# Reworked PE warm-up and filler matmuls in the start-up phase, with a zeroed weight buffer as their operand

A Trainium2 kernel in raw Bass, reviewed for correctness before it was run.

## The reference

~~~python
import jax
import jax.numpy as jnp
from jax import lax
import numpy as np
D_MODEL = 1024
BATCH = 1
SEQ = 256
DEPTH = 2
DEC_BATCH = 1
DEC_SEQ = 64
PAST_LEN = 256
CHUNK = 64
D_PLE = 256
N_ATT = (DEPTH + 1) // 2
N_REC = DEPTH // 2
HEAD_DIM = 64
FOX_HEADS = 8
Q_BLOCK = 128
SWA_HEADS = 8
SWA_KV_HEADS = 2
SWA_GROUP = SWA_HEADS // SWA_KV_HEADS
WINDOW = 128
WINDOW_CHUNKS = WINDOW // CHUNK
ML_HEADS = 4
ML_QK = 128
ML_V = 256
D_FF = 4096
CONV_W = 3
EPS = 1e-6
NEG = -1e30
ATT_SIZES = (FOX_HEADS * HEAD_DIM, FOX_HEADS * HEAD_DIM, FOX_HEADS * HEAD_DIM, FOX_HEADS, SWA_HEADS * HEAD_DIM, SWA_KV_HEADS * HEAD_DIM, SWA_KV_HEADS * HEAD_DIM)
REC_SIZES = (ML_HEADS * ML_QK, ML_HEADS * ML_QK, ML_HEADS * ML_V, ML_HEADS, ML_HEADS, ML_HEADS * ML_V)
ATT_IN = 3 * FOX_HEADS * HEAD_DIM + FOX_HEADS + SWA_HEADS * HEAD_DIM + 2 * SWA_KV_HEADS * HEAD_DIM
REC_IN = 2 * ML_HEADS * ML_QK + 2 * ML_HEADS * ML_V + 2 * ML_HEADS
ATT_OUT = (FOX_HEADS + SWA_HEADS) * HEAD_DIM
REC_OUT = ML_HEADS * ML_V
kernel_name = 'hybrid_fox_swa_mlstm_stream_step'
def rmsnorm(x, g):
    xf = x.astype(jnp.float32)
    y = xf * lax.rsqrt(jnp.mean(xf * xf, axis=-1, keepdims=True) + EPS)
    return (y * g.astype(jnp.float32)).astype(x.dtype)
def split_cols(z, sizes):
    idx, acc = [], 0
    for s in sizes[:-1]:
        acc += s
        idx.append(acc)
    return jnp.split(z, idx, axis=-1)
def fox_block(q, k, v, fq, fk, qpos, kpos):
    s = jnp.einsum('bqhd,bkhd->bhqk', q, k, preferred_element_type=jnp.float32) * (HEAD_DIM ** -0.5)
    s = s + (jnp.transpose(fq, (0, 2, 1))[..., :, None] - jnp.transpose(fk, (0, 2, 1))[..., None, :])
    s = jnp.where(kpos[None, :] <= qpos[:, None], s, NEG)
    w = jax.nn.softmax(s, axis=-1)
    return jnp.einsum('bhqk,bkhd->bqhd', w.astype(v.dtype), v)
def fox_prompt(q, k, v, logf):
    b, S, h, d = q.shape
    nb = S // Q_BLOCK
    F = jnp.cumsum(logf, axis=1)
    pos = jnp.arange(S)
    qb = jnp.swapaxes(q.reshape(b, nb, Q_BLOCK, h, d), 0, 1)
    fb = jnp.swapaxes(F.reshape(b, nb, Q_BLOCK, h), 0, 1)
    pb = pos.reshape(nb, Q_BLOCK)
    o = lax.map(lambda a: fox_block(a[0], k, v, a[1], F, a[2], pos), (qb, fb, pb))
    return jnp.swapaxes(o, 0, 1).reshape(b, S, h, d)
def fox_sample(q, k, v, logf, ck, cv, clogf):
    P, S = ck.shape[1], q.shape[1]
    k_all = jnp.concatenate([ck.astype(k.dtype), k], axis=1)
    v_all = jnp.concatenate([cv.astype(v.dtype), v], axis=1)
    F = jnp.cumsum(jnp.concatenate([clogf.astype(jnp.float32), logf], axis=1), axis=1)
    return fox_block(q, k_all, v_all, F[:, P:], F, P + jnp.arange(S), jnp.arange(P + S))
def sink_attend(q, k, v, sink, valid):
    s = jnp.einsum('bnqhgd,bnkhd->bnhgqk', q, k, preferred_element_type=jnp.float32) * (HEAD_DIM ** -0.5)
    s = jnp.where(valid[None, :, None, None, None, :], s, NEG)
    sk = sink.astype(jnp.float32)[None, None, :, :, None, None]
    m = jnp.maximum(jnp.max(s, axis=-1, keepdims=True), sk)
    e = jnp.exp(s - m)
    w = e / (jnp.sum(e, axis=-1, keepdims=True) + jnp.exp(sk - m))
    return jnp.einsum('bnhgqk,bnkhd->bnqhgd', w.astype(v.dtype), v)
def swa_prompt(q, k, v, sink):
    b, S = q.shape[:2]
    nc = S // CHUNK
    qc = q.reshape(b, nc, CHUNK, SWA_KV_HEADS, SWA_GROUP, HEAD_DIM)
    def band(a):
        ac = a.reshape(b, nc, CHUNK, SWA_KV_HEADS, HEAD_DIM)
        ap = jnp.pad(ac, ((0, 0), (WINDOW_CHUNKS, 0), (0, 0), (0, 0), (0, 0)))
        return jnp.concatenate([ap[:, j:j + nc] for j in range(WINDOW_CHUNKS + 1)], axis=2)
    key_chunk = jnp.arange(nc)[:, None] - WINDOW_CHUNKS + (jnp.arange((WINDOW_CHUNKS + 1) * CHUNK) // CHUNK)[None, :]
    o = sink_attend(qc, band(k), band(v), sink, key_chunk >= 0)
    return o.reshape(b, S, SWA_HEADS * HEAD_DIM)
def swa_sample(q, k, v, sink, ck, cv):
    b, S = q.shape[:2]
    rows = ck.shape[1]
    k_all = jnp.concatenate([ck.astype(k.dtype), k], axis=1)
    v_all = jnp.concatenate([cv.astype(v.dtype), v], axis=1)
    valid = jnp.ones((1, k_all.shape[1]), dtype=bool)
    o = sink_attend(q[:, None], k_all[:, None], v_all[:, None], sink, valid)
    return o.reshape(b, S, SWA_HEADS * HEAD_DIM), k_all[:, -rows:], v_all[:, -rows:]
def att_mixer(h, w_in, fox_fb, swa_sink, w_out, fox_cache, swa_cache):
    b, S, _ = h.shape
    qa, ka, va, fa, qb, kb, vb = split_cols(h @ w_in, ATT_SIZES)
    qa = qa.reshape(b, S, FOX_HEADS, HEAD_DIM)
    ka = ka.reshape(b, S, FOX_HEADS, HEAD_DIM)
    va = va.reshape(b, S, FOX_HEADS, HEAD_DIM)
    logf = jax.nn.log_sigmoid(fa.astype(jnp.float32) + fox_fb.astype(jnp.float32))
    qb = qb.reshape(b, S, SWA_KV_HEADS, SWA_GROUP, HEAD_DIM)
    kb = kb.reshape(b, S, SWA_KV_HEADS, HEAD_DIM)
    vb = vb.reshape(b, S, SWA_KV_HEADS, HEAD_DIM)
    sink = swa_sink.reshape(SWA_KV_HEADS, SWA_GROUP)
    if fox_cache is None:
        oa = fox_prompt(qa, ka, va, logf)
        ob = swa_prompt(qb, kb, vb, sink)
        rows = min(WINDOW, S)
        swa_state = (kb[:, S - rows:], vb[:, S - rows:])
    else:
        oa = fox_sample(qa, ka, va, logf, fox_cache[0], fox_cache[1], fox_cache[2])
        ob, sk, sv = swa_sample(qb, kb, vb, sink, swa_cache[0], swa_cache[1])
        swa_state = (sk, sv)
    out = jnp.concatenate([oa.reshape(b, S, FOX_HEADS * HEAD_DIM), ob], axis=-1) @ w_out
    return out, (ka, va, logf.astype(h.dtype)), swa_state
def mlstm_chunk(state, inp):
    C, n, m = state
    q, k, v, ig, lf = inp
    L = q.shape[1]
    bt = jnp.transpose(jnp.cumsum(lf, axis=1), (0, 2, 1))
    it = jnp.transpose(ig, (0, 2, 1))
    causal = jnp.tril(jnp.ones((L, L), dtype=bool))
    log_d = jnp.where(causal, bt[..., :, None] - bt[..., None, :] + it[..., None, :], NEG)
    log_s = bt + m[..., None]
    m_t = jnp.maximum(log_s, jnp.max(log_d, axis=-1))
    d = jnp.exp(log_d - m_t[..., None])
    s_dec = jnp.exp(log_s - m_t)
    w = jnp.einsum('blhk,bshk->bhls', q, k) * d
    num = jnp.einsum('bhls,bshv->blhv', w, v) + jnp.einsum('bhl,blhk,bhkv->blhv', s_dec, q, C)
    den = jnp.sum(w, axis=-1) + s_dec * jnp.einsum('blhk,bhk->bhl', q, n)
    den = jnp.maximum(jnp.abs(den), jnp.exp(-m_t))
    hh = num / jnp.transpose(den, (0, 2, 1))[..., None]
    m_new = m_t[..., -1]
    g = jnp.exp(bt[..., -1:] - bt + it - m_new[..., None])
    sc = jnp.exp(bt[..., -1] + m - m_new)
    C_new = sc[..., None, None] * C + jnp.einsum('bhs,bshk,bshv->bhkv', g, k, v)
    n_new = sc[..., None] * n + jnp.einsum('bhs,bshk->bhk', g, k)
    return (C_new, n_new, m_new), hh
def mlstm_mixer(h, w_in, ig_b, fg_b, norm_g, w_out, state):
    b, S, _ = h.shape
    f32 = jnp.float32
    q, k, v, ig, fg, og = split_cols(h @ w_in, REC_SIZES)
    q = q.reshape(b, S, ML_HEADS, ML_QK).astype(f32)
    k = k.reshape(b, S, ML_HEADS, ML_QK).astype(f32) * (ML_QK ** -0.5)
    v = v.reshape(b, S, ML_HEADS, ML_V).astype(f32)
    ig = ig.astype(f32) + ig_b.astype(f32)
    lf = jax.nn.log_sigmoid(fg.astype(f32) + fg_b.astype(f32))
    if state is None:
        nc = S // CHUNK
        def to_chunks(a):
            return jnp.swapaxes(a.reshape((b, nc, CHUNK) + a.shape[2:]), 0, 1)
        init = (jnp.zeros((b, ML_HEADS, ML_QK, ML_V), f32), jnp.zeros((b, ML_HEADS, ML_QK), f32), jnp.zeros((b, ML_HEADS), f32))
        new_state, hs = lax.scan(mlstm_chunk, init, (to_chunks(q), to_chunks(k), to_chunks(v), to_chunks(ig), to_chunks(lf)))
        hh = jnp.swapaxes(hs, 0, 1).reshape(b, S, ML_HEADS, ML_V)
    else:
        st = (state[0].astype(f32), state[1].astype(f32), state[2].astype(f32))
        new_state, hh = mlstm_chunk(st, (q, k, v, ig, lf))
    hh = rmsnorm(hh, norm_g.reshape(ML_HEADS, ML_V)).reshape(b, S, REC_OUT)
    out = (jax.nn.sigmoid(og.astype(f32)) * hh).astype(h.dtype) @ w_out
    return out, (new_state[0].astype(h.dtype), new_state[1].astype(h.dtype), new_state[2].astype(h.dtype))
def conv_ffn(h, w_up, conv_w, conv_b, w_down, conv_state):
    b, S, _ = h.shape
    g, u = jnp.split(h @ w_up, 2, axis=-1)
    hist = jnp.zeros((b, CONV_W - 1, D_FF), g.dtype) if conv_state is None else conv_state.astype(g.dtype)
    gp = jnp.concatenate([hist, g], axis=1)
    gc = conv_b
    for j in range(CONV_W):
        gc = gc + gp[:, j:j + S] * conv_w[j]
    y = (jax.nn.gelu(gc) * u) @ w_down
    return y, gp[:, S:]
def trunk(x, pe, prm, fox_cache, swa_cache, ml_state, conv_state):
    fox_new, swa_new, ml_new, conv_new = [], [], [], []
    for i in range(DEPTH):
        h = rmsnorm(x, prm['ln_mix_pre'][i])
        if i % 2 == 0:
            a = i // 2
            fc = None if fox_cache is None else (fox_cache[0][a], fox_cache[1][a], fox_cache[2][a])
            sc = None if swa_cache is None else (swa_cache[0][a], swa_cache[1][a])
            mix, fs, ss = att_mixer(h, prm['w_att_in'][a], prm['fox_fb'][a], prm['swa_sink'][a], prm['w_att_out'][a], fc, sc)
            fox_new.append(fs)
            swa_new.append(ss)
        else:
            r = i // 2
            st = None if ml_state is None else (ml_state[0][r], ml_state[1][r], ml_state[2][r])
            mix, ms = mlstm_mixer(h, prm['w_rec_in'][r], prm['rec_ig_b'][r], prm['rec_fg_b'][r], prm['rec_norm'][r], prm['w_rec_out'][r], st)
            ml_new.append(ms)
        x = x + rmsnorm(mix, prm['ln_mix_post'][i])
        cst = None if conv_state is None else conv_state[i]
        f, cs = conv_ffn(rmsnorm(x, prm['ln_ffn_pre'][i]), prm['w_ffn_up'][i], prm['ffn_conv_w'][i], prm['ffn_conv_b'][i], prm['w_ffn_down'][i], cst)
        conv_new.append(cs)
        x = x + rmsnorm(f, prm['ln_ffn_post'][i])
        x = x + jax.nn.sigmoid(x @ prm['w_ple_gate'][i]) * (pe[i] @ prm['w_ple'][i])
    def stack(states):
        return tuple(jnp.stack(list(parts)) for parts in zip(*states))
    return x, stack(fox_new), stack(swa_new), stack(ml_new), jnp.stack(conv_new)
def setup_inputs(seed: int = 0) -> dict:
    key = jax.random.key(seed)
    ks = iter(jax.random.split(key, 40))
    def nrm(shape, scale):
        return scale * jax.random.normal(next(ks), shape, jnp.float32)
    swa_rows = min(WINDOW, PAST_LEN)
    return {
        'x_prompt': nrm((BATCH, SEQ, D_MODEL), 1.0),
        'x_sample': nrm((DEC_BATCH, DEC_SEQ, D_MODEL), 1.0),
        'p_prompt': nrm((DEPTH, BATCH, SEQ, D_PLE), 1.0),
        'p_sample': nrm((DEPTH, DEC_BATCH, DEC_SEQ, D_PLE), 1.0),
        'cache_fox_k': nrm((N_ATT, DEC_BATCH, PAST_LEN, FOX_HEADS, HEAD_DIM), 1.0),
        'cache_fox_v': nrm((N_ATT, DEC_BATCH, PAST_LEN, FOX_HEADS, HEAD_DIM), 1.0),
        'cache_fox_logf': jax.nn.log_sigmoid(3.0 + nrm((N_ATT, DEC_BATCH, PAST_LEN, FOX_HEADS), 0.5)),
        'cache_swa_k': nrm((N_ATT, DEC_BATCH, swa_rows, SWA_KV_HEADS, HEAD_DIM), 1.0),
        'cache_swa_v': nrm((N_ATT, DEC_BATCH, swa_rows, SWA_KV_HEADS, HEAD_DIM), 1.0),
        'state_mlstm_c': nrm((N_REC, DEC_BATCH, ML_HEADS, ML_QK, ML_V), 0.1),
        'state_mlstm_n': nrm((N_REC, DEC_BATCH, ML_HEADS, ML_QK), 0.5),
        'state_mlstm_m': nrm((N_REC, DEC_BATCH, ML_HEADS), 1.0),
        'state_ffn_conv': nrm((DEPTH, DEC_BATCH, CONV_W - 1, D_FF), 1.0),
        'ln_mix_pre': 1.0 + nrm((DEPTH, D_MODEL), 0.02),
        'ln_mix_post': 1.0 + nrm((DEPTH, D_MODEL), 0.02),
        'ln_ffn_pre': 1.0 + nrm((DEPTH, D_MODEL), 0.02),
        'ln_ffn_post': 1.0 + nrm((DEPTH, D_MODEL), 0.02),
        'w_att_in': nrm((N_ATT, D_MODEL, ATT_IN), D_MODEL ** -0.5),
        'fox_fb': 2.0 + nrm((N_ATT, FOX_HEADS), 0.5),
        'swa_sink': nrm((N_ATT, SWA_HEADS), 0.5),
        'w_att_out': nrm((N_ATT, ATT_OUT, D_MODEL), ATT_OUT ** -0.5),
        'w_rec_in': nrm((N_REC, D_MODEL, REC_IN), D_MODEL ** -0.5),
        'rec_ig_b': nrm((N_REC, ML_HEADS), 0.1),
        'rec_fg_b': 3.0 + nrm((N_REC, ML_HEADS), 0.5),
        'rec_norm': 1.0 + nrm((N_REC, REC_OUT), 0.02),
        'w_rec_out': nrm((N_REC, REC_OUT, D_MODEL), REC_OUT ** -0.5),
        'w_ffn_up': nrm((DEPTH, D_MODEL, 2 * D_FF), D_MODEL ** -0.5),
        'ffn_conv_w': nrm((DEPTH, CONV_W, D_FF), CONV_W ** -0.5),
        'ffn_conv_b': nrm((DEPTH, D_FF), 0.02),
        'w_ffn_down': nrm((DEPTH, D_FF, D_MODEL), D_FF ** -0.5),
        'w_ple': nrm((DEPTH, D_PLE, D_MODEL), D_PLE ** -0.5),
        'w_ple_gate': nrm((DEPTH, D_MODEL, D_MODEL), D_MODEL ** -0.5),
    }
def reference(x_prompt, x_sample, p_prompt, p_sample, cache_fox_k, cache_fox_v, cache_fox_logf, cache_swa_k, cache_swa_v, state_mlstm_c, state_mlstm_n, state_mlstm_m, state_ffn_conv, ln_mix_pre, ln_mix_post, ln_ffn_pre, ln_ffn_post, w_att_in, fox_fb, swa_sink, w_att_out, w_rec_in, rec_ig_b, rec_fg_b, rec_norm, w_rec_out, w_ffn_up, ffn_conv_w, ffn_conv_b, w_ffn_down, w_ple, w_ple_gate):
    prm = {
        'ln_mix_pre': ln_mix_pre, 'ln_mix_post': ln_mix_post, 'ln_ffn_pre': ln_ffn_pre, 'ln_ffn_post': ln_ffn_post,
        'w_att_in': w_att_in, 'fox_fb': fox_fb, 'swa_sink': swa_sink, 'w_att_out': w_att_out,
        'w_rec_in': w_rec_in, 'rec_ig_b': rec_ig_b, 'rec_fg_b': rec_fg_b, 'rec_norm': rec_norm, 'w_rec_out': w_rec_out,
        'w_ffn_up': w_ffn_up, 'ffn_conv_w': ffn_conv_w, 'ffn_conv_b': ffn_conv_b, 'w_ffn_down': w_ffn_down,
        'w_ple': w_ple, 'w_ple_gate': w_ple_gate,
    }
    y_prompt, p_fox, p_swa, p_ml, p_conv = trunk(x_prompt, p_prompt, prm, None, None, None, None)
    y_sample, s_fox, s_swa, s_ml, s_conv = trunk(
        x_sample, p_sample, prm,
        (cache_fox_k, cache_fox_v, cache_fox_logf),
        (cache_swa_k, cache_swa_v),
        (state_mlstm_c, state_mlstm_n, state_mlstm_m),
        state_ffn_conv)
    return (y_prompt, y_sample,
            p_fox[0], p_fox[1], p_fox[2], p_swa[0], p_swa[1], p_ml[0], p_ml[1], p_ml[2], p_conv,
            s_fox[0], s_fox[1], s_fox[2], s_swa[0], s_swa[1], s_ml[0], s_ml[1], s_ml[2], s_conv)
_drawn_inputs = setup_inputs
def setup_inputs(seed=0):
    import zlib
    import numpy as np
    out = dict(_drawn_inputs(seed))
    spreads = {}
    factors = {'cache_fox_logf': 3.061, 'ln_ffn_post': 2.853, 'swa_sink': 8.0, 'rec_norm': 5.449}
    for name, (base, spread) in spreads.items():
        noise = np.random.default_rng([zlib.crc32(name.encode()), seed]).standard_normal(out[name].shape)
        drawn = base * np.exp(spread * noise) if base else spread * noise
        out[name] = jnp.asarray(drawn.astype(out[name].dtype))
    for name, factor in factors.items():
        out[name] = (out[name] * factor).astype(out[name].dtype)
    return out
~~~

## The kernel before

This version passed the check below.

Parts that the change does not touch are left out, as marked.

~~~python
from contextlib import ExitStack
import concourse.bass as bass
from concourse import mybir
ACT = mybir.ActivationFunctionType
ALU = mybir.AluOpType
F32 = mybir.dt.float32
F32R = mybir.dt.float32r
X = mybir.AxisListType.X
P = 128
D = 1024
KT = D // P
TP, TS = 256, 64
T = TP + TS
FF = 4096
FT = FF // P
PAST = 256
HD = 64
NH = 8
MH, DK, DV = 4, 128, 256
EPS = 1e-6
NEG = -1e30
R = 4
TOK = [(0, 128), (128, 128), (256, 64)]
TURNED = [(slice(0, P), slice(0, P)), (slice(P, TP), slice(0, P)), (slice(T - P, T), slice(TS, P))]
ATT_COLS = [2056, 2184] + [1544 + P * p for p in range(4)] + [512 * j + P * p for p in range(4) for j in range(3)]
REC_UNITS = ([("q", h) for h in range(4)] + [("k", h) for h in range(4)] + [("v", j) for j in range(4)] + [("og", 0), ("og", 1), ("v", 4), ("v", 5)]
             + [("og", 2), ("og", 3), ("v", 6), ("v", 7)] + [("og", j) for j in range(4, 8)])
REC_COLS = [{"q": 0, "k": 512, "v": 1024, "og": 2056}[kind] + P * j for kind, j in REC_UNITS]
REC_AT = {unit: i for i, unit in enumerate(REC_UNITS)}
# ... lines 30 to 34 left out
N_UNITS = at
AHEAD = 3
FIRST = 2
WARM = 16
K_ORDER = [4, 5, 6, 7, 0, 1, 2, 3]
# ... lines 40 to 99 left out
GROUPS = {key: n for n, key in enumerate(group_order())}
# ... lines 101 to 117 left out
BANKS, PREVIOUS = group_banks()
NORMS = {f"{stage}{l}": 4 * l + i for l in range(2) for i, stage in enumerate(("mixpre", "mixpost", "ffnpre", "ffnpost"))}
DIRECT = 3
ADDED = {stage: range(DIRECT + 1 if stage.startswith("ffnpre") else 1, KT - 1) for stage in NORMS}
# ... lines 122 to 125 left out
def encoder_step(nc, I, O):
    ctx = ExitStack()
    with ctx:
        def sb(name, shape, dt=F32):
            return ctx.enter_context(nc.sbuf_tensor(name, shape, dt))
        made = {}
        def sem(name):
            if name not in made:
                made[name] = ctx.enter_context(nc.semaphore(name))
            return made[name]
        ARENA = 2 * FT * T * 4
# ... lines 137 to 139 left out
        FH = nc_at("hidden_hi", [P, FT, T], F32R, offset=base)
        FL = nc_at("hidden_lo", [P, FT, T], F32R, offset=base + FT * T * 4)
        scr0 = base + 8 * T * 4
        scr1 = base + FT * T * 4 + 24 * T * 4
        OH, OL = FH[:, 0:8, :], FL[:, 24:32, :]
# ... lines 145 to 186 left out
        QB = scratch("QB", [P, 8, P])
        MFox = scratch("MFox", [P, 384])
        MSwa = scratch("MSwa", [P, 256])
        MS = scratch("MS", [P, T])
# ... lines 191 to 204 left out
        MT = scratch("MT", [P, 448])
        C = scratch("C", [P, MH, DV + 1])
        Y = scratch("Y", [P, 2, 3, DV])
        wide = scratch("wide", [P, KT, 100], F32R)
        NM = scratch("NM", [P, T], F32R)
        selM = scratch("selM", [P, MH], F32R)
        G = scratch("G", [P, T])
# ... lines 212 to 234 left out
        PC = sb("PC", [P, 2, P])
        NC = sb("NC", [P, 2, P])
# ... lines 237 to 252 left out
        bank = [ctx.enter_context(nc.psum_tensor(f"bank{i}", [P, 512], F32)) for i in range(8)]
# ... lines 254 to 262 left out
        READ = {}
# ... lines 264 to 377 left out
        def _(pool):
# ... lines 379 to 381 left out
            def link(ins):
                n[0] += 1
                ins.then_inc(ch, 1)
                pool.wait_ge(ch, n[0])
            link(g.memset(ident[:], 0.0))
            link(g.affine_select(out=ident[:], in_=ident[:], compare_op=ALU.not_equal, fill=1.0, base=0,
                                 pattern=[[-1, P]], channel_multiplier=1))
            g.memset(mark[:], 0.0)
            g.memset(cst[:, 2:5], -0.5)
            link(g.memset(cst[:, 1:2], 1.0))
            g.memset(ones[:], 1.0).then_inc(sem("const"), 1)
            link(g.memset(MFox[:], 0.0))
            link(g.affine_select(out=MFox[:, 256:384], in_=MFox[:, 256:384], compare_op=ALU.is_ge, fill=NEG, base=0,
# ... lines 395 to 425 left out
            pool.dma_start(kcache[:], I["cache_fox_k"][0, 0].rearrange("(t p) h d -> p t (h d)", p=P)).then_inc(ld_cache, 16)
            pool.dma_start(bcol[:, 0:1], I["fox_fb"].rearrange("a h -> h a"), allow_slow_non_contiguous=True).then_inc(sem("ld_bias"), 16)
            pool.dma_start(bcol[0:4, 1:2], I["rec_ig_b"].rearrange("a h -> h a"), allow_slow_non_contiguous=True).then_inc(sem("ld_bias"), 16)
            pool.dma_start(bcol[0:4, 2:3], I["rec_fg_b"].rearrange("a h -> h a"), allow_slow_non_contiguous=True).then_inc(sem("ld_bias"), 16)
            pool.dma_start(bcol[0:4, 3:4], I["state_mlstm_m"][0].rearrange("a h -> h a"), allow_slow_non_contiguous=True).then_inc(sem("ld_bias"), 16)
            pool.dma_start(prow[0:96, 1, :], I["ffn_conv_w"][1].rearrange("t (j c) -> (t j) c", c=P)).then_inc(par, 16)
            pool.dma_start(prow[96:128, 1, :], I["ffn_conv_b"][1].rearrange("(j c) -> j c", c=P)).then_inc(par, 16)
# ... lines 433 to 439 left out
            n_st = [0]
            def store(dst, src, short_rows=False):
                pool.dma_start(dst, src, allow_slow_non_contiguous=short_rows).then_inc(st, 16)
                n_st[0] += 1
            for l in range(2):
# ... lines 445 to 469 left out
                else:
# ... lines 471 to 475 left out
                    pool.dma_start(C[:, :, DV:DV + 1], I["state_mlstm_n"][0, 0].rearrange("h (k a) -> k h a", a=1),
                                   allow_slow_non_contiguous=True).then_inc(sem("ld_state"), 16)
                    pool.dma_start(m0[:], I["state_mlstm_m"][0].to_broadcast([P, MH])).then_inc(sem("ld_state"), 16)
                    g.memset(NM[:].bitcast(F32), 0.0)
# ... lines 480 to 507 left out
                    store(O["s_ml_c"][0, 0].rearrange("h k v -> k h v"), C[:, :, 0:DV])
                    store(O["s_ml_n"][0, 0].rearrange("h (k a) -> k h a", a=1), C[:, :, DV:DV + 1], True)
                    store(O["p_ml_m"][0].rearrange("a h -> h a"), G[32:36, TP - 1:TP], True)
                    store(O["s_ml_m"][0].rearrange("a h -> h a"), G[32:36, T - 1:T], True)
                add_squares(pool, g, f"mixpost{l}")
                inverse_rms(f"mixpost{l}")
# ... lines 514 to 523 left out
                else:
                    pool.wait_ge(sem("Cp"), MH)
                    store(O["p_ml_c"][0, 0].rearrange("h k v -> k h v"), Cp[:, :, 0:DV])
                    store(O["p_ml_n"][0, 0].rearrange("h (k a) -> k h a", a=1), Cp[:, :, DV:DV + 1], True)
                def ffn_round(it):
                    for s in range(2):
# ... lines 530 to 548 left out
        def _(pe):
            mmul = nc.tensor.matmul
            trans = nc.tensor.transpose
            def block3(u, k, out, rh, rl, first, last, end):
                a, b = wh[:, u % R, k * P:(k + 1) * P], wl[:, u % R, k * P:(k + 1) * P]
                mmul(out, a, rh[:, k, :], start=first, stop=False)
                mmul(out, a, rl[:, k, :], start=False, stop=False)
                m = mmul(out, b, rh[:, k, :], start=False, stop=last)
                if end:
                    m.then_inc(unit_used, 1)
            def unit(u, out, rh, rl, first=True, last=True, hook=None, it=0, ks=range(8)):
                if 0 in ks:
                    pe.wait_ge(lo_ready, it + (u + 1))
# ... lines 562 to 565 left out
            def ahead(us, gs, rh, rl, hi_wait, lo_wait, summed=None):
                for k in range(8):
# ... lines 568 to 570 left out
                        tile_sums(k - 2, k == 2)
                    for u, gi in zip(us, gs):
                        if k == 0:
                            bank_free(pe, gi)
                            pe.wait_ge(lo_ready, u + 1)
                        for w in (wh, wl):
                            mmul(gbank(gi)[:, 0:T], w[:, u % R, k * P:(k + 1) * P], rh[:, k, :], start=w is wh and k == 0, stop=False)
                    lo_wait(k)
                    for u, gi in zip(us, gs):
                        m = mmul(gbank(gi)[:, 0:T], wh[:, u % R, k * P:(k + 1) * P], rl[:, k, :], start=False, stop=k == 7)
                        if k == 7:
                            m.then_inc(unit_used, 1)
            def prenorm_waits(stage):
                return [lambda k: pe.wait_ge(sem("h_hi"), eights(stage, k)), lambda k: pe.wait_ge(sem("h_lo"), eights(stage, k))]
            def tile_sums(j, first, last=False):
                for t, c in enumerate((0, P, T - P)):
                    m = mmul(bank[4][:, t:t + 1], sqb[:, j, c:c + P], ones[:, 0:1], start=first and t == 0, stop=last, skip_group_check=True)
                if last:
                    m.then_inc(sem("sq_sum"), 1)
            def stats(stage):
                base = ADDED[stage][0] - 1
                pe.wait_ge(sem("sq_added"), added(stage, len(ADDED[stage])))
                tile_sums(base, base == 0)
                pe.wait_ge(sem("sq"), 8 * NORMS[stage] + KT)
                tile_sums(KT - 1, False, True)
            def spread_rms(stage):
                pe.wait_ge(sem("rcol"), NORMS[stage] + 1)
                for t, (t0, n) in enumerate(TOK):
                    m = mmul(bank[5][:, t0:t0 + n], rcol[:, t:t + 1].to_broadcast([P, P]), ident[:, P - n:P], start=True, stop=True)
                m.then_inc(sem("rms_rows"), 1)
            def rms_at(stage, at):
                return lambda k: spread_rms(stage) if k == at else None
            def turn_rows(gi, n_rows, src, col):
                for t in range(3):
                    m = trans(gbank(gi)[:, t * P:(t + 1) * P], src(t)[:, col * P:(col + 1) * P], ident[:])
                m.then_inc(done(gi), 1)
            pe.wait_ge(sem("const"), 1)
            pe.wait_ge(sem("const_step"), 3)
            pe.wait_ge(sem("pads"), 2)
            def parameters(i):
                l, rows = i // 2, (prow, nrow)[i % 2]
                n = (P, 96 + 8 * l)[i % 2]
                gi = gid("par", i)
                bank_free(pe, gi)
                trans(gbank(gi)[:, 0:n], rows[0:n, l, :], ident[0:n, 0:n]).then_inc(done(gi), 1)
            for i in range(WARM):
                mmul(bank[7][:, 0:P], ones[:], ident[:], start=True, stop=True)
            pe.wait_ge(sem("ld_x"), 48)
            for j in range(KT):
                gi = gid("x", j)
                bank_free(pe, gi)
                turn_rows(gi, T, lambda t: xtok[:, t, :], j)
                if j == 1:
                    pe.wait_ge(sem("ld_norms0"), 16 * 5)
                    parameters(1)
                if j >= 3:
                    for i in range(3):
                        mmul(bank[7][:, 0:P], ones[:], ident[:], start=True, stop=True)
            def narrow(l):
                gi = gid(f"narrow{l}", 0)
                bank_free(pe, gi)
                if l:
                    pe.wait_ge(sem("wide"), 1)
                else:
                    pe.wait_ge(sem("narrow_split"), 1)
                weights = wide if l else wide0
                out = gbank(gi)[0:weights.shape[2], 0:T]
                for k in range(KT):
                    mmul(out, weights[:, k, :], hH[:, k, :], start=k == 0, stop=False)
                    m = mmul(out, weights[:, k, :], hL[:, k, :], start=False, stop=k == KT - 1)
                m.then_inc(done(gi), 1)
            def in_unit(l, i, hook=None, ks=range(8)):
                gi = gid(f"in{l}", i)
                if 0 in ks:
                    bank_free(pe, gi)
                unit(UNITS[f"in{l}"] + i, gbank(gi)[:, 0:T], hH, hL, hook=hook, ks=ks)
            def out_block(l, i, at):
                gi, u = gid(f"out{l}", i), UNITS[f"out{l}"] + i
                pe.wait_ge(sem(f"o_lo{l}"), at + 1)
                if at == 0:
                    bank_free(pe, gi)
                    pe.wait_ge(lo_ready, u + 1)
                block3(u, K_ORDER[at] if l == 0 else at, gbank(gi)[:, 0:T], OH, OL, at == 0, at == 7, at == 7)
            def out_blocks(l, at):
                for i in range(2):
                    out_block(l, i, at)
            def input_attention():
                ahead([UNITS["in0"] + i for i in range(FIRST)], [gid("in0", i) for i in range(FIRST)], hH, hL,
                      *prenorm_waits("mixpre0"))
                in_unit(0, 2, lambda k: stats("mixpre0") if k == 5 else None)
                in_unit(0, 3, rms_at("mixpre0", 6))
                for name, i in attention_events():
                    if name == "u":
                        in_unit(0, i)
                    elif name == "par":
                        if i == 0:
                            pe.wait_ge(sem("ld_par0"), 16 * 2)
                        if i == 2:
                            pe.wait_ge(sem("ld_par1"), 16 * 8)
                        parameters(i)
                    elif name == "pe":
                        if i == 0:
                            pe.wait_ge(sem("ld_pe"), 64)
# ... lines 674 to 696 left out
            def turn_cache(j):
# ... lines 698 to 703 left out
                for t in range(2 if j < 4 else 1):
                    m = trans(gbank(gi)[:, t * P:(t + 1) * P], kcache[:, t, j * P:(j + 1) * P] if j < 4 else kcs[:], ident[:])
                m.then_inc(done(gi), 1)
            def turn_forget():
# ... lines 708 to 710 left out
                for t, (t0, n) in enumerate(TOK):
                    trans(gbank(gi)[0:n, t * 8:t * 8 + 8], lfz[0][:, t0:t0 + n], ident[0:8, 0:8])
                for t in range(2):
                    m = trans(gbank(gi)[0:8, 64 + t * P:64 + (t + 1) * P], clf[:, t, :], ident[:])
                m.then_inc(done(gi), 1)
            def turn_tok(name, i):
# ... lines 717 to 720 left out
                for t, (tokens, _) in enumerate(TURNED):
                    m = trans(gbank(gi)[:, t * P:(t + 1) * P], src[:, tokens], ident[:])
                m.then_inc(done(gi), 1)
            def scores(s):
# ... lines 725 to 742 left out
                if fox:
                    for t in range(2):
                        for half in range(2):
                            hf, h = 64 * half, 2 * p + half
                            mmul(bank[4 + half][:, t * P:t * P + (t + 1) * P], selR[hf:hf + 40, h:h + 1].to_broadcast([40, P]),
                                 FrowR[hf:hf + 40, 0:(t + 1) * P], start=t == 0, stop=False, skip_group_check=True)
                    mmul(bank[6][:, 0:T], selS[:, 2 * p:2 * p + 2, :].rearrange("p a b -> p (a b)"), FrowR[0:40, TP:TP + T],
                         start=True, stop=False, skip_group_check=True)
                for t in range(2):
                    for half in range(2):
                        hf = 64 * half
                        m = mmul(bank[4 + half][:, t * P:t * P + (t + 1) * P], q[hf:hf + 64, t * P:(t + 1) * P], k[hf:hf + 64, 0:(t + 1) * P],
                                 start=not fox and t == 0, stop=True, skip_group_check=True)
                        if t:
                            m.then_inc(sem("s_done"), 1)
                pe.wait_ge(sem("queries"), 2 * s + 2)
                mmul(bank[6][:, 0:w], QB[:, s, :], kc, start=not fox, stop=True, skip_group_check=True)
                mmul(bank[6][:, w:w + TS], QB[:, s, :], k[:, TP:T], start=False, stop=True, skip_group_check=True).then_inc(sem("s_done"), 1)
            def turn_weights(s):
                b = s % 2
                for half in range(2):
# ... lines 764 to 766 left out
                    for i, c in enumerate((0, P, 2 * P)):
                        m = trans(gbank(gi)[:, i * P:(i + 1) * P], S_sb[:, b, 384 * half + c:384 * half + c + P], ident[:])
                    m.then_inc(done(gi), 1)
                gi = gid("pt_s", s)
# ... lines 771 to 773 left out
                for i in range(n):
                    trans(gbank(gi)[:, i * P:(i + 1) * P], S_sb[:, b, 768 + i * P:768 + (i + 1) * P], ident[:])
                trans(gbank(gi)[:, n * P:(n + 1) * P], S_sb[:, b, 768 + n * P - 64:768 + n * P + 64], ident[:]).then_inc(done(gi), 1)
            def values(s):
                fox, p = s > 3, s % 4
# ... lines 779 to 784 left out
                V = Vtok if fox else Stok
                for t in range(2):
                    for half in range(2):
                        hf, W = 64 * half, (PTe, PTo)[half]
                        mmul(gbank(gi)[hf:hf + 64, t * P:TP], V[:, t, c[half]:c[half] + 64], W[:, 2 * t * P:2 * t * P + (2 - t) * P],
                             start=t == 0, stop=t == 1)
                pe.wait_ge(sem("pt_s"), s + 1)
# ... lines 792 to 794 left out
                for i in range(n + 1):
                    for half in range(2):
# ... lines 797 to 799 left out
                        else:
                            v = vcache[:, i, c[half]:c[half] + 64] if fox else vcs[:, c[half] - P:c[half] - P + 64]
                        m = mmul(gbank(gi)[hf:hf + 64, TP:T], v, PTs[:, i * P + hf:i * P + hf + 64], start=i == 0, stop=i == n)
                m.then_inc(done(gi), 1)
            def prompt_state(h):
# ... lines 805 to 808 left out
                for t in range(2):
                    m = mmul(gbank(gi)[:, 0:DV + 1], Kg[:, h, t, :], Vaug[:, h, t, :], start=t == 0, stop=t == 1)
                m.then_inc(done(gi), 1)
            def input_recurrent():
                for e in recurrent_events():
# ... lines 814 to 823 left out
                    elif name == "out":
                        out_blocks(1, a[0])
                    elif name == "rows":
                        gi = gid("rows")
                        bank_free(pe, gi)
                        pe.wait_ge(sem("rows_ready"), 1)
                        for t, (tokens, _) in enumerate(TURNED):
                            m = trans(gbank(gi)[:, t * P:(t + 1) * P], G[:, tokens], ident[:])
                        m.then_inc(done(gi), 1)
                    elif name == "spread":
# ... lines 834 to 837 left out
                        pe.wait_ge(sem("sel_M"), 1)
                        mmul(gbank(gi)[:, 0:T], selM[:, h:h + 1].to_broadcast([P, P]), NM[:], start=True, stop=True).then_inc(done(gi), 1)
                    elif name == "W":
                        h = a[0]
# ... lines 842 to 844 left out
                        b, q, k = gbank(gi), mix[:, h, :], mix[:, 4 + h, :]
                        mmul(b[:, 0:TP], k[:, 0:P], q[:, 0:TP], start=True, stop=True)
                        mmul(b[:, TP:TP + P], k[:, P:TP], q[:, P:TP], start=True, stop=True)
                        mmul(b[:, 384:448], k[:, T - P:T], q[:, TP:T], start=True, stop=True).then_inc(done(gi), 1)
                    elif name == "ktok":
                        h = a[0]
# ... lines 851 to 853 left out
                        for t, (tokens, _) in enumerate(TURNED):
                            m = trans(gbank(gi)[:, t * P:(t + 1) * P], mix[:, 4 + h, tokens], ident[:])
                        m.then_inc(done(gi), 1)
                    elif name == "vtok":
                        h = a[0]
                        pe.wait_ge(sem("in_read1"), REC_AT["v", 2 * h + 1] + 1)
                        for i, tiles in enumerate(((0, 1), (2,))):
                            gi = gid("vtok", 2 * h + i)
                            bank_free(pe, gi)
                            for c, t in enumerate(tiles):
                                for v in range(2):
                                    m = trans(gbank(gi)[:, c * DV + v * P:c * DV + (v + 1) * P], sqb[:, 2 * h + v, TURNED[t][0]], ident[:])
                            m.then_inc(done(gi), 1)
                    elif name == "Y":
# ... lines 868 to 875 left out
                        for t in range(3):
# ... lines 877 to 881 left out
                            for i, (weights, values) in enumerate(terms[t]):
                                m = mmul(gbank(gi)[:, 0:DV + 1], weights, values, start=i == 0, stop=i == len(terms[t]) - 1)
                            m.then_inc(done(gi), 1)
                    elif name == "Cs":
# ... lines 886 to 888 left out
                        pe.wait_ge(sem("Kg"), h + 1)
                        mmul(gbank(gi)[:, 0:DV + 1], Kg[:, h, 2, :], Vaug[:, h, 2, :], start=True, stop=True).then_inc(done(gi), 1)
                    elif name == "heads":
                        h = a[0]
                        pe.wait_ge(sem("Yn"), 3 * h + 3)
                        for v in range(2):
                            gi = gid("heads", 2 * h + v)
                            bank_free(pe, gi)
                            for t in (0, 2, 1):
                                m = trans(gbank(gi)[:, TURNED[t][0]], Y[:, h % 2, t, v * P:(v + 1) * P], ident[:])
                            m.then_inc(done(gi), 1)
            for l in range(2):
# ... lines 901 to 957 left out
                for i in range(8):
# ... lines 959 to 963 left out
                    if i == 0:
                        gi = gid(f"cs{l}", 0)
                        bank_free(pe, gi)
                        trans(gbank(gi)[:, 0:P], cs[:].rearrange("p a j -> p (a j)"), ident[:]).then_inc(done(gi), 1)
                stats(f"ffnpost{l}")
                ple_blocks(4, 6)
# ... lines 970 to 1000 left out
        def _(act):
            A = nc.scalar.activation
# ... lines 1003 to 1103 left out
            def input_recurrent():
# ... lines 1105 to 1109 left out
                A(selM[0:4, :], ident[0:4, 0:4], ACT.Copy)
                A(selM[32:36, :], ident[0:4, 0:4], ACT.Copy).then_inc(sem("sel_M"), 1)
                for e in recurrent_events():
                    name, a = e[0], e[1:]
                    if name == "unit":
# ... lines 1115 to 1125 left out
                        if kind == "og":
                            act.wait_ge(sem("in_read1"), i + 1)
                            A(sig[:, j, :], sig[:, j, :], ACT.Sigmoid).then_inc(sem("og"), 1)
                    elif name == "rows":
                        act.wait_ge(sem("rows_read"), 1)
                        A(tokG[:, 0:2, 32:36], tokG[:, 0:2, 32:36], ACT.Exp, scale=-1.0)
# ... lines 1132 to 1138 left out
                    elif name == "spread":
# ... lines 1140 to 1145 left out
                        for t, (c, w) in enumerate(((0, TP), (TP, P), (384, TS))):
                            rows = TURNED[t][1]
                            ins = A(Dm[rows, h, c:c + w], Dm[rows, h, c:c + w], ACT.Exp, bias=tokG[rows, t, h:h + 1])
                        ins.then_inc(sem("D"), 1)
                    elif name == "ktok":
# ... lines 1151 to 1154 left out
                        for t, last in enumerate((TP - 1, 383, 447)):
                            rows = TURNED[t][1]
                            ins = A(Kg[rows, h, t, :], gbank(gi)[rows, t * P:(t + 1) * P], ACT.Copy, scale=Dm[rows, h, last:last + 1])
                        ins.then_inc(sem("Kg"), 1)
                    elif name == "vtok":
# ... lines 1160 to 1166 left out
                    elif name == "Y":
# ... lines 1168 to 1170 left out
                        for t in range(3):
                            rows = TURNED[t][1]
                            gi = gid("Y", 3 * h + t)
                            bank_full(act, gi)
                            A(Y[rows, h % 2, t, :], gbank(gi)[rows, 0:DV], ACT.Square, accum_out=yf["ss"][rows, h % 2, t:t + 1]).then_inc(sem("Yss"), 1)
                    elif name == "heads":
                        for v in range(2):
# ... lines 1178 to 1181 left out
            for l in range(2):
# ... lines 1183 to 1222 left out
                u0 = UNITS[f"up{l}"]
                def ffn_round(it, first=False):
                    A(mark[:], mark[:], ACT.Gelu_apprx_tanh)
                    if first:
                        hi(u0 + R)
                        hi(u0 + 1 + R)
                    for s in range(2):
# ... lines 1230 to 1240 left out
                        A(FH[:, bass.ds(j, 1), :].rearrange("p a t -> p (a t)"), fb[:, s, :], ACT.Copy).then_inc(sem(f"f_hi{l}"), 1)
                ffn_round(0, True)
                with act.Fori(1, FT // 2) as it:
                    ffn_round(it)
# ... lines 1245 to 1283 left out
        def _(dve):
            V = nc.vector
            def lo(u, it=None):
# ... lines 1287 to 1290 left out
                else:
                    dve.wait_ge(hi_ready, it * 4 + (u + 1))
                V.tensor_tensor(wl[:, u % R, :], raw[:, u % R, :], wh[:, u % R, :].bitcast(F32), ALU.subtract).then_inc(lo_ready, 1)
            def prenorm_lo(stage, l, j, col):
                dve.wait_ge(sem("h_hi"), eights(stage, j))
                V.scalar_tensor_tensor(out=hL[:, j, :], in0=xT[:, j, :], scalar=NC[:, l, col + j:col + j + 1],
                                       in1=hH[:, j, :].bitcast(F32), op0=ALU.mult, op1=ALU.subtract).then_inc(sem("h_lo"), 1)
            def mean_square(stage):
                dve.wait_ge(sem("sq_sum"), NORMS[stage] + 1)
                V.tensor_scalar(ms[:], bank[4][:, 0:3], 1.0 / D, EPS, ALU.mult, ALU.add).then_inc(sem("ms"), 1)
            def rms_rows(stage):
                dve.wait_ge(sem("rms_rows"), NORMS[stage] + 1)
                V.tensor_copy(rstd[:], bank[5][:, 0:T]).then_inc(sem("rstd"), 1)
                dve.wait_ge(sem("rstd"), NORMS[stage] // 2 + 1)
            def postnorm(stage, low, lag, between):
# ... lines 1306 to 1309 left out
                for j in range(KT):
                    V.tensor_tensor(mix[:, j, :], mix[:, j, :], bank[5][:, 0:T], ALU.mult).then_inc(sem("post_vector"), 1)
                    dve.wait_ge(sem("post_vector"), k0 + j + 1)
                    V.tensor_tensor(xT[:, j, :], xT[:, j, :], mix[:, j, :], ALU.add).then_inc(sem("x_vector"), 1)
# ... lines 1314 to 1319 left out
                lo(between[KT])
            def scaled(l, i, dst, rows=slice(0, P), factor=None, src_rows=None, last=True, name=None):
                sr = src_rows or rows
                src = gbank(gid(name or f"in{l}", i))[sr, 0:T]
                if factor is None:
# ... lines 1325 to 1351 left out
                    scaled(0, i, mix[:, 2 + i, :], factor=HD ** -0.5)
                elif kind == 0:
                    scaled(0, i, mix[:, p, :], factor=HD ** -0.5)
                else:
                    scaled(0, i, (kT, sqb)[kind - 1][:, p, :])
            def scores_moved(s):
                fox, b = s > 3, s % 2
                if s >= 2:
                    bank_full(dve, gid("pt_s", s - 2))
                if s == 0:
                    dve.wait_ge(sem("const2"), 1)
                    dve.wait_ge(sem("sinks"), 3)
                masks = [MFox[:, 2 * P:], MFox[:, P:]] * 2 + [MS[:]] if fox else [MSwa[:, P:], MSwa[:]] * 2 + [MFox[:, 0:P + TS]]
                for i, (bk, c0, c, w) in enumerate(pieces(s)):
                    if i % 2 == 0:
                        dve.wait_ge(sem("s_done"), 3 * s + i // 2 + 1)
                    V.tensor_tensor_reduce(out=S_sb[:, b, c:c + w], in0=bank[bk][:, c0:c0 + w], in1=masks[i], scale=-1.0,
                                           scalar=3e38 if fox else nsink5[:, s, i:i + 1], op0=ALU.add, op1=ALU.min,
                                           accum_out=nmax[:, b, i:i + 1]).then_inc(sem("s_moved"), 1)
                if not fox:
                    dve.wait_ge(sem("s_moved"), 5 * s + 5)
                    V.tensor_tensor(dm[:, b, :], nmax[:, b, :], sink5[:, s, :], ALU.add).then_inc(sem("sink_in"), 1)
            def normalise(s):
                b = s % 2
                dve.wait_ge(sem("s_exp"), 5 * s + 5)
                if s < 4:
                    dve.wait_ge(sem("sink_exp"), s + 1)
                    V.tensor_tensor(aden[:, b, :], aden[:, b, :], es[:, b, :], ALU.add).then_inc(sem("a_inv"), 1)
                    dve.wait_ge(sem("a_inv"), 2 * s + 1)
                V.reciprocal(ainv[:, b, :], aden[:, b, :]).then_inc(sem("a_inv"), 1)
                dve.wait_ge(sem("a_inv"), 2 * s + 2 if s < 4 else s + 5)
                for i, (_, _, c, w) in enumerate(pieces(s)):
                    V.tensor_scalar(S_sb[:, b, c:c + w], S_sb[:, b, c:c + w], ainv[:, b, i:i + 1], None, ALU.mult).then_inc(sem("p_ready"), 1)
            def pt_copy(s):
                gi = gid("pt_o", s)
                bank_full(dve, gi)
                if s:
                    dve.wait_ge(done(gid("o", s - 1)), s)
                V.tensor_copy(PTo[:], gbank(gi)[:, 0:384]).then_inc(sem("pt_o"), 1)
            def o_lo(s):
                dve.wait_ge(sem("o_hi0"), s + 1)
                j = K_ORDER[s]
                V.tensor_tensor(OL[:, j, :], gbank(gid("o", s))[:, 0:T], OH[:, j, :].bitcast(F32), ALU.subtract).then_inc(sem("o_lo0"), 1)
            V.memset(xtok[TS:P, 2, :], 0.0).then_inc(sem("pads"), 1)
            V.memset(petok[TS:P, :, 2, :], 0.0).then_inc(sem("pads"), 1)
            def input_attention():
                def par_in(i):
                    bank_full(dve, gid("par", i))
                    n = (P, 96 + 8 * (i // 2))[i % 2]
                    V.tensor_copy((PC, NC)[i % 2][:, i // 2, 0:n], gbank(gid("par", i))[:, 0:n]).then_inc(sem("par_in"), 1)
                def sink_rows(half):
                    src = sinkb[:].rearrange("p (a b) -> p a b", b=2)[:, :, half:half + 1]
                    rows = slice(64 * half, 64 * half + 64)
                    V.tensor_copy(sink5[:, :, 2 * half:2 * half + 1], src)
                    V.tensor_copy(sink5[:, :, 2 * half + 1:2 * half + 2], src)
                    V.tensor_copy(sink5[rows, :, 4:5], src[rows]).then_inc(sem("sinks"), 1)
                    if half:
                        dve.wait_ge(sem("sinks"), 2)
                        V.tensor_scalar(nsink5[:].rearrange("p a b -> p (a b)"), sink5[:].rearrange("p a b -> p (a b)"), -1.0, None, ALU.mult).then_inc(sem("sinks"), 1)
                def x_in(j):
                    gi = gid("x", j)
                    bank_full(dve, gi)
                    V.tensor_copy(xT[:, j, :], gbank(gi)[:, 0:T]).then_inc(sem("x_in"), 1)
                x_in(0)
                x_in(1)
                par_in(1)
                x_in(2)
                x_in(3)
                lo(0)
                x_in(4)
                x_in(5)
                lo(1)
                x_in(6)
                prenorm_lo("mixpre0", 0, 0, 64)
                x_in(7)
                for j in range(1, 8):
                    prenorm_lo("mixpre0", 0, j, 64)
                lo(2)
                lo(3)
                add_squares(dve, V, "mixpre0")
                dve.wait_ge(sem("narrow_hi"), 1)
                V.tensor_tensor(wide0[:, :, 32:40], wnr[:, 0], wide0[:, :, 0:8].bitcast(F32), ALU.subtract)
                V.tensor_tensor(wnL[:], wnr[:, 1], wnH[:].bitcast(F32), ALU.subtract).then_inc(sem("narrow_split"), 1)
                dve.wait_ge(sem("ld_band"), 16 * 3)
                sink_rows(0)
                mean_square("mixpre0")
                lo(4)
                sink_rows(1)
                lo(5)
                rms_rows("mixpre0")
                in0_read(0)
# ... lines 1443 to 1543 left out
            def input_recurrent():
# ... lines 1545 to 1558 left out
                def head_norm(h):
# ... lines 1560 to 1562 left out
                    for t in range(3):
                        rows = TURNED[t][1]
                        gi = gid("Y", 3 * h + t)
                        dve.wait_ge(sem("Yss"), 3 * h + t + 1)
                        ins = V.tensor_scalar(den[rows, t:t + 1], gbank(gi)[rows, DV:DV + 1], -1.0, tokG[rows, t, 32 + h:33 + h], ALU.mult, ALU.max)
                    link(ins)
                    for t in range(3):
                        rows = TURNED[t][1]
                        ins = V.tensor_tensor(den[rows, t:t + 1], gbank(gid("Y", 3 * h + t))[rows, DV:DV + 1], den[rows, t:t + 1], ALU.max)
                    link(ins)
                    link(V.reciprocal(r, den))
# ... lines 1574 to 1576 left out
                def head_scale(h):
# ... lines 1578 to 1581 left out
                    for t in range(3):
                        rows = TURNED[t][1]
                        V.tensor_scalar(Y[rows, b, t, :], gbank(gid("Y", 3 * h + t))[rows, 0:DV], f[rows, t:t + 1], None, ALU.mult).then_inc(sem("Yn"), 1)
                for e in recurrent_events():
                    name, a = e[0], e[1:]
# ... lines 1587 to 1605 left out
                    elif name == "narrow":
                        gate_rows()
                    elif name == "rows":
                        gi = gid("rows")
                        bank_full(dve, gi)
                        src = gbank(gi)[:, 0:3 * P].rearrange("p (t c) -> p t c", t=3)[:, :, 0:36]
# ... lines 1612 to 1651 left out
            for l in range(2):
# ... lines 1653 to 1665 left out
                u0, g0 = UNITS[f"up{l}"], gid(f"up{l}", 0)
                def ffn_round(it, first=False):
                    for s in range(2):
                        j = it * 2 + s
# ... lines 1670 to 1727 left out
_OUTS = [
# ... lines 1729 to 1736 left out
def kernel(**inputs):
# ... lines 1738 to 1742 left out
    for name, a in inputs.items():
        a = np.ascontiguousarray(a)
        arrays[f"in_{name}"] = a
        ins[name] = nc.dram_tensor(f"in_{name}", a.shape, F32, kind="ExternalInput").ap()
    outs = {n: nc.dram_tensor(f"out_{n}", s, F32, kind="ExternalOutput").ap() for n, s in _OUTS}
# ... lines 1748 to 1751 left out
~~~

## The change

The tensor engine should be kept busy from the first moment, so that its clock is already up when the real projections begin. The fp32 warm-up products of `ones` and `ident` are replaced by float32r products of a zeroed region, slot 3 of `wl`, which the vector engine clears before any weight needs it. The opening burst then waits on that memset as well as on the Pool-built constants. Between the `x` transposes a table gives each tile its own filler width and count, sized to the gaps there.

~~~diff
--- before.py
+++ after.py
@@ -612,10 +612,18 @@
                 n = (P, 96 + 8 * l)[i % 2]
                 gi = gid("par", i)
                 bank_free(pe, gi)
                 trans(gbank(gi)[:, 0:n], rows[0:n, l, :], ident[0:n, 0:n]).then_inc(done(gi), 1)
-            for i in range(WARM):
-                mmul(bank[7][:, 0:P], ones[:], ident[:], start=True, stop=True)
+            def throwaway(n, count, halves=False):
+                zeros = wl[:, 3, 0:512]
+                for i in range(count):
+                    if halves:
+                        rows = slice(64 * (i % 2), 64 * (i % 2) + 64)
+                        mmul(bank[6 + i % 2][rows, 0:n], zeros[:, 0:64], zeros[:, 0:n], start=True, stop=True)
+                    else:
+                        mmul(bank[7][:, 0:n], zeros[:, 0:P], zeros[:, 0:n], start=True, stop=True)
+            pe.wait_ge(sem("pads"), 3)
+            throwaway(512, 13)
             pe.wait_ge(sem("ld_x"), 48)
             for j in range(KT):
                 gi = gid("x", j)
                 bank_free(pe, gi)
@@ -623,10 +631,9 @@
                 if j == 1:
                     pe.wait_ge(sem("ld_norms0"), 16 * 5)
                     parameters(1)
                 if j >= 3:
-                    for i in range(3):
-                        mmul(bank[7][:, 0:P], ones[:], ident[:], start=True, stop=True)
+                    throwaway(*{3: (512, 4), 4: (256, 6), 5: (320, 5), 6: (512, 4), 7: (128, 6)}[j])
             def narrow(l):
                 gi = gid(f"narrow{l}", 0)
                 bank_free(pe, gi)
                 if l:
@@ -1393,8 +1400,9 @@
                 j = K_ORDER[s]
                 V.tensor_tensor(OL[:, j, :], gbank(gid("o", s))[:, 0:T], OH[:, j, :].bitcast(F32), ALU.subtract).then_inc(sem("o_lo0"), 1)
             V.memset(xtok[TS:P, 2, :], 0.0).then_inc(sem("pads"), 1)
             V.memset(petok[TS:P, :, 2, :], 0.0).then_inc(sem("pads"), 1)
+            V.memset(wl[:, 3, 0:512].bitcast(F32), 0.0).then_inc(sem("pads"), 1)
             def input_attention():
                 def par_in(i):
                     bank_full(dve, gid("par", i))
                     n = (P, 96 + 8 * (i // 2))[i % 2]
~~~

## The check

The check is the build for the chip, then a run in the instruction-level simulator with its race detector on. The run must end, and the outputs must be finite and agree with the reference within bounds. The ways it can end:

A. it passes
B. a data race: two accesses to the same memory (SBUF, PSUM or DRAM) that nothing orders, a PSUM bank conflict among them
C. a semaphore race: a wait that different increments can meet, or an increment or clear that is not ordered with a wait and can change what the wait sees
D. deadlock or hang: instructions wait on each other for ever, whether the build finds the cycle, the simulator stops, or the run times out
E. NaN or inf turns up in an output or on the way
F. wrong values: finite, but they differ from the reference by more than the check allows
G. a read of memory that was never written or still holds another tile's data, or an access out of bounds
H. the build refuses the kernel: no space, an operand or instruction that the hardware rules do not allow, or a check of the builder such as low-precision accumulation
I. the chip stops the program with an error

## The review, before the run

**Zeroed operand, first write to first read.** DVE runs `V.memset(wl[:, 3, 0:512].bitcast(F32), 0.0)` as its third `pads` increment. PE runs `pe.wait_ge(sem("pads"), 3)` before `throwaway(512, 13)`. The increments are 1 + 1 + 1, all from DVE and in order, so the older wait for 2 stays valid. The memset has no wait in front of it, so no cycle arises. The zeros are written before they are read, and no read passes column 512.

**Dtypes and shapes.** `wl` already goes into `mmul` beside float32r operands. Clearing a float32r tensor through a float32 view has a precedent in `g.memset(NM[:].bitcast(F32), 0.0)`. The widths 512, 256, 320 and 128 each fit one 2 KiB bank. The `halves` branch is never called, so bank 6 is untouched.

**Bank 7.** The old filler wrote columns 0:128 of this bank at the same points of the program. Groups start at column 0, so a group living there would have collided already. The wider output adds no reader. PE writes in program order, and the next group in the bank starts with `start=True`. The products are discarded, so numerics cannot change.

**Reuse of `wl` slot 3.** This deserves the least trust. `ones` and `ident` were constant once built, but slot 3 is a live weight buffer. With `R = 4`, `lo(3)` writes all of `wl[:, 3, :]` on DVE. The readers that must finish first are the opening burst and the fillers at j = 3, 4, 5, 6 and 7.

- DVE's last visible wait on PE before `lo(3)` is `bank_full` in `x_in(7)`, which waits for `done(gid("x", 7))`.
- That increment sits on the last transpose of `turn_rows` for j = 7. PE completes in order, so it covers the opening burst and the fillers of j = 3 to 6.
- The j = 7 filler is issued after that transpose: `throwaway` with (128, 6). Six matmuls read `wl[:, 3, 0:128]` both as stationary and as moving operand, and none increments a semaphore.

The rest of DVE's path to `lo(3)` can be followed.

- `prenorm_lo` for j = 1 to 7 waits on `h_hi`, which ACT produces from `xT`.
- `lo(2)` and `lo(3)` wait on `hi_ready` 3 and 4, from ACT's weight split.
- A slot-reuse wait on `unit_used` has nothing to ask for at u = 3, because no earlier unit used that slot.
- PE's next increments are the two `unit_used` in `ahead`, at k = 7 after `h_lo`. Nothing visible makes `lo(3)` or ACT's `hi(3)` wait for them.
- `sq_sum` comes later: `stats` needs `add_squares`, which DVE runs after `lo(3)`.

So the six reads and the write of `lo(3)` have no happens-before edge between them. The Trainium skill's architecture page says that engines run as independent streams and order each other only through semaphores. In time the gap is wide: DVE has a PSUM copy, seven `prenorm_lo` operations and a 1024-column subtraction to do first, while the fillers are short. Values should therefore come out right. A detector that looks only for accesses overlapping in time would stay silent, while one that follows semaphore order should report the pair.

**DVE's memset against its own `lo(3)`.** This is ordered through `pads`, then PE, then `done(x, …)`, then DVE.

**What remains unseen.** The hidden lines of `lo`, and ACT's part of `input_attention`, could hold an edge from PE. The earlier version needed none for the first four units, so this is unlikely.

A 0.20, B 0.73, C 0.02, D 0.01, E 0.01, F 0.01, G 0.01, H 0.01, I 0.00.

Forecast: B

## The result

The version failed with a data race.

~~~text
RaceCondition: Single-core race (core 0)
WRITE(wl) without proper synchronization with prior op READ(wl) which is PE instruction #63, but this WRITE is only synchronized with PE instructions through #57.
Prior Instruction I-953 :  PE Matmult out=[dt.float32@bank7_set:[[512, 128], [1, 128]]] in=[dt.float32r@wl_set+3072:[[4096, 128], [1, 128]], dt.float32r@wl_set+3072:[[4096, 128], [1, 128]]] start_tensor_calc=True stop_tensor_calc=True tile_size=(128, 128) tile_position=(0, 0) 
Current Instruction I-7481 : DVE TensorTensor wait:S[hi_ready]>=4 out=[dt.float32r@wl_set+3072:[[4096, 128], [1, 1024]]] in=[dt.float32@raw_set+3072:[[4096, 128], [1, 1024]], dt.float32@wh_set+3072:[[4096, 128], [1, 1024]]] op=AluOpType.subtract  update:S[lo_ready]++1
~~~

## The repair

A later version passed the same check. Against the failing version:

~~~diff
--- before.py
+++ after.py
@@ -626,19 +626,19 @@
             pe.wait_ge(sem("ld_x"), 48)
             for j in range(KT):
                 gi = gid("x", j)
                 bank_free(pe, gi)
                 turn_rows(gi, T, lambda t: xtok[:, t, :], j)
                 if j == 1:
                     pe.wait_ge(sem("ld_norms0"), 16 * 5)
                     parameters(1)
                 if j >= 3:
-                    throwaway(*{3: (512, 4), 4: (256, 6), 5: (320, 5), 6: (512, 4), 7: (128, 6)}[j])
+                    throwaway(*{3: (512, 4), 4: (256, 6), 5: (128, 8), 6: (320, 5), 7: (64, 0)}[j])
             def narrow(l):
                 gi = gid(f"narrow{l}", 0)
                 bank_free(pe, gi)
                 if l:
                     pe.wait_ge(sem("wide"), 1)
                 else:
                     pe.wait_ge(sem("narrow_split"), 1)
                 weights = wide if l else wide0
                 out = gbank(gi)[0:weights.shape[2], 0:T]
~~~

## Why

The fault is the last entry of the filler table, used after the transposes of tile 7:

`throwaway(*{3: (512, 4), 4: (256, 6), 5: (320, 5), 6: (512, 4), 7: (128, 6)}[j])`

together with `zeros = wl[:, 3, 0:512]`. The old fillers read `ones` and `ident`, which are not rewritten by the weight pipeline. The new ones read slot 3 of `wl`. With `R = 4`, that is the slot `lo(3)` overwrites through `V.tensor_tensor(wl[:, u % R, :], raw[:, u % R, :], wh[:, u % R, :].bitcast(F32), ALU.subtract)`.

The tool's numbers can be counted out from the PE code, taking each matmul or transpose as one instruction.

- The opening burst is 13, so #1 to #13.
- Tiles 0, 1 and 2 have three transposes each, and `parameters(1)` adds one after tile 1. That reaches #23.
- Tile 3 has 3 + 4 and reaches #30. Tile 4 has 3 + 6 and reaches #39. Tile 5 has 3 + 5 and reaches #47. Tile 6 has 3 + 4 and reaches #54.
- The three transposes of tile 7 are #55 to #57. Its six fillers are #58 to #63.

The message names the read as PE instruction #63 and says the write is ordered only through #57. Those are the last filler of tile 7 and the last transpose of tile 7. The operands agree: both inputs sit at `wl_set+3072`, which is slot 3 of 1024 columns, and both are 128 wide, as in `7: (128, 6)`. The writer is a DVE subtract with `wait:S[hi_ready]>=4`, over 1024 columns of the same slot, which is `lo(3)`.

The chain is therefore as follows; nothing orders step 3 against steps 2 and 4.

1. PE issues the transposes of tile 7. The last one carries `m.then_inc(done(gi), 1)`.
2. DVE passes `bank_full` in `x_in(7)`. From here it knows that PE has finished everything through #57, the earlier fillers included.
3. PE issues #58 to #63, and none of them increments a semaphore.
4. DVE goes on through `prenorm_lo` and `lo(2)` to `lo(3)`. Its wait on `hi_ready` concerns ACT's weight split. By the tool's account nothing it waits for carries a later PE instruction.

This is a write after a read with no edge between the two.

The repair changes the table to `7: (64, 0)`. With a count of 0, `throwaway` issues nothing after the transposes of tile 7. By the same count, its last filler is the last one of tile 6, #58, and the transposes of tile 7 are #59 to #61. Every read of slot 3 by a filler then precedes the `done` increment on which DVE already waits. That is a cure, since the unordered reads are gone and the rest have a real edge.

The other changed entries, `5: (128, 8)` and `6: (320, 5)`, only change the width and count of the fillers there. Fillers of tiles 5 and 6 were ordered before `lo(3)` in the failing version too. The width 64 has no effect when the count is 0.

The evidence does not settle what losing the filler after tile 7 costs in time. An edge that kept those six fillers, such as an increment on the last one and a wait on DVE before `lo(3)`, was not run.

## On a chip

Wrong outputs look unlikely on a chip: the late party is a read whose products go to bank 7 and are never used, and by the Trainium skill's page on PSUM the next matmul there with the first-in-group flag overwrites what it addresses. If `lo(3)` overtook a filler, the filler would multiply weight bytes in place of zeros. This rests on the visible code and that page, since no chip run is shown and some groups of bank 7 are left out.

## The review in hindsight

The forecast and the cause were right. The deciding step was to ask which PE instruction DVE's last wait covers: "That increment sits on the last transpose of `turn_rows` for j = 7." From there it found that the six matmuls of (128, 6) come after it and that "none increments a semaphore", which is exactly the gap between #57 and #63 in the message.

Two points could be tighter. The review said "Values should therefore come out right" because of the gap in time. The firmer reason, which it had written earlier, is that the products are discarded, so even a late read would not matter. It also put 0.20 on passing, and it left open whether the detector looks only at accesses overlapping in time. The run shows that this detector reports a missing semaphore edge.

## What to carry to other kernels

When filler or dummy work changes its operand from a constant to a live buffer, list every later write of that buffer and find the wait that covers the last read. A semaphore increment on one engine covers, of that engine's own work, at most what it issued up to the increment, so a wait on it does not cover work issued after the increment; before a write by another engine, that work needs a later increment, on itself or behind it, that the writer also waits for, directly or through a third engine that has waited for it. The check reported this pair although the result of the read is thrown away. The repaired version dropped the reads after the last covered increment and passed; if such reads are moved instead, check again which wait covers the last of them.
